# A change to a kernel

A Trainium2 kernel in raw Bass. Each change is traced through the code before it is run; then its result is given, and at the end why.

## The inputs

From the reference program:

~~~python
D_MODEL = 1024
BATCH = 1
SEQ = 512
DEPTH = 2
N_A_LAYERS = DEPTH // 2
N_B_LAYERS = DEPTH - N_A_LAYERS
D_FF = 4 * D_MODEL
NORM_EPS = 1e-6
CHUNK = 128
SGU_WIDTH = D_MODEL
SGU_GROUPS = 8
SGU_GROUP_DIM = SGU_WIDTH // SGU_GROUPS
N_HEADS = 16
N_KV_HEADS = 4
HEADS_PER_GROUP = N_HEADS // N_KV_HEADS
HEAD_DIM = D_MODEL // N_HEADS
CMP_BLOCK = 32
CMP_STRIDE = 16
CMP_HIDDEN = 4 * HEAD_DIM
SEL_BLOCK = 64
N_SELECT = 16
WINDOW = 512
Q_BLOCK = 16
N_BRANCH = 3
FORCE_SCORE = 1e4
DEPTH_2 = 1
D_MIX = D_MODEL
SB_HEADS = 8
SB_HEAD_DIM = 64
SB_WIDTH = SB_HEADS * SB_HEAD_DIM
DF_HEADS = 4
DF_HEAD_DIM = 64
DF_V_DIM = 2 * DF_HEAD_DIM
DF_QK_WIDTH = DF_HEADS * 2 * DF_HEAD_DIM
DF_WIDTH = DF_HEADS * DF_V_DIM
IN_COLS = 4 * SB_WIDTH + 2 * DF_QK_WIDTH + 2 * DF_WIDTH
BLOCK_Q = 128
EPS = 1e-6
_drawn_inputs = setup_inputs
def setup_inputs(seed=0):
    out = dict(first_inputs(seed))
    for name, value in second_inputs(seed + 1).items():
        if name != "x":
            out[name + "_2"] = value
    return out
def setup_inputs(seed=0):
    import zlib
    import numpy as np
    out = dict(_drawn_inputs(seed))
    spreads = {}
    factors = {'a_ln_b': 3.959,
     'cmp_b1': 6.476,
     'cmp_b2': 3.415,
     'norm_g_2': 8.0,
     'b_ada_2': 8.0,
     'q_norm_g_2': 8.0,
     'k_norm_g_2': 8.0,
     'lambda_q1_2': 4.761,
     'lambda_k1_2': 8.0,
     'lambda_q2_2': 64.0,
     'lambda_k2_2': 64.0,
     'subln_g_2': 36.606}
    for name, (base, spread) in spreads.items():
        noise = np.random.default_rng([zlib.crc32(name.encode()), seed]).standard_normal(out[name].shape)
        drawn = base * np.exp(spread * noise) if base else spread * noise
        out[name] = __import__('jax').numpy.asarray(drawn.astype(out[name].dtype))
    for name, factor in factors.items():
        out[name] = (out[name] * factor).astype(out[name].dtype)
    return out
~~~

## The kernel

This version passes the check below. Parts that the changes do not touch are left out, as marked.

~~~python
import math
import numpy as np
import concourse.bass as bass
from concourse import mybir
F32 = mybir.dt.float32
F32R = mybir.dt.float32r
BF16 = mybir.dt.bfloat16
ALU = mybir.AluOpType
ACT = mybir.ActivationFunctionType
AX_X = mybir.AxisListType.X
RADD = bass.bass_isa.ReduceOp.add
P = 128
T, D = 512, 1024
# ... lines 14 to 20 left out
HEADS, GROUPS, HD = 16, 4, 64
CMP, CMP_STRIDE, CMP_BLOCK = 31, 16, 32
LAM_INIT = 0.8 - 0.6 * math.exp(-0.3 * 0)
# ... lines 24 to 26 left out
Q_POS, Q_B2, Q_QG, Q_KG, Q_SUB, PAR2 = 0, 32, 33, 34, 35, 36
# ... lines 28 to 47 left out
SV_CHUNK, SG_CHUNK, DF_CHUNK, OUT_CHUNK = 48, 49, 50, 54
# ... lines 49 to 52 left out
def program(nc, x, c, ada_w, ada_b, norm_g, a_w_in, a_ln_g, a_ln_b, a_w_s, a_b_s, a_w_out, kv_ada_w,
# ... lines 54 to 57 left out
    def at(name, shape, dt, offset):
        return nc.alloc_sbuf_tensor_at(name, shape, dt, offset=offset)
# ... lines 60 to 63 left out
    X, _ = sb("X", [P, TT, D])
# ... lines 65 to 71 left out
    WH, o_w = sb("WH", [P, 4, 2048], F32R)
    MRAW, o_mraw = sb("MRAW", [P, 2, 4, 512])
    MACC, o_macc = sb("MACC", [P, 512])
    MROW, _ = sb("MROW", [P, 512])
    GB, _ = sb("GB", [P, 2, 512])
    GATE, o_gate = sb("GATE", [P, 3, D])
    RB, o_rb = sb("RB", [P, 2, 512])
    SQ, _ = sb("SQ", [P, 2, 512])
    sb("RK_END", [P, 32])
    IDENT, _ = sb("IDENT", [P, P])
    C1, _ = sb("C1", [P, PAR1])
    C02, _ = sb("C02", [P, P + PAR2])
    MCOL, _ = sb("MCOL", [P, P])
    AB, _ = sb("AB", [P, 2, 8])
    AB2, _ = sb("AB2", [P, 2, 8])
    SCT, _ = sb("SCT", [P, 2, 8])
    CS, _ = sb("CS", [P, 8])
    ST, _ = sb("ST", [P, 3, 8])
    EPST, _ = sb("EPST", [P, 1])
    GT, o_gt = sb("GT", [P, TT, GROUPS * 4 * 3])
    SM, _ = sb("SM", [P, 48])
    NS, _ = sb("NS", [P, 2, TT])
    ONES, _ = sb("ONES", [P, 1])
# ... lines 95 to 99 left out
    M3 = [at("M3a", [P, 4, 512], F32, o_w + 24576), at("M3b", [P, 4, 512], F32, o_y + 8192)]
# ... lines 101 to 114 left out
    VT = at("VT", [P, 2, TT, GROUPS * HD], F32, o_macc)
    RK = at("RK", [P, 2, 8, 130], F32, o_rb)
    CW1 = [at("CW1k", [P, 16, 256], F32, o_mraw), at("CW1v", [P, 16, 256], F32, o_hid)]
    w_at = [o_w]
    def scratch(name, shape, dt=F32):
        t = at(name, shape, dt, w_at[0])
        w_at[0] += -(-int(np.prod(shape[1:])) * 4 // 32) * 32
        assert w_at[0] <= o_w + 32768
# ... lines 123 to 126 left out
    W2K, W2V = scratch("W2K", [P, 2, 2, HD]), scratch("W2V", [P, 2, HD])
    B2V = scratch("B2V", [CMP, HD])
    KC = scratch("KC", [P, GROUPS, 2, 32], F32R)
    KCh, KCl = KC[:, :, 0, :], KC[:, :, 1, :]
    VC = scratch("VC", [P, GROUPS, 2 * HD])
    MD, IDB = scratch("MD", [P, P], BF16), scratch("IDB", [P, P], BF16)
    MCM = scratch("MCM", [P, TT, 32], BF16)
    assert w_at[0] <= o_w + 16384
    w_at[0] = o_w + 16384
# ... lines 136 to 139 left out
        ("SQT", o_hid), ("SKT", o_hid + 8192), ("SV", o_hid + 16384), ("SG", o_hid + 24576),
        ("DQ", o_y), ("DK", o_y + 8192), ("DG", o_mraw), ("DV", o_mraw + 8192))]
    SQT, SKT, SV, SG, DQ, DK, DG, DV = second
    SBH, SBL = at("SBH", [P, 4, T], F32R, o_hid), at("SBL", [P, 4, T], F32R, o_hid + 8192)
# ... lines 144 to 150 stand in the diff
    LOWER, LOWER_L = (at(n, [P, 768], dt, o_macc + 2048) for n, dt in (("LOWER", F32), ("LOWER_L", F32R)))
    LOWER_H = at("LOWER_H", [P, 640], F32R, o_macc + 5120)
    TRI, NON = (at(n, [P, P], F32R, o_rb + 2048 + 512 * i) for i, n in enumerate(("TRI", "NON")))
    MS, IDS = (at(n, [P, P], BF16, o_rb + 3072 + 256 * i) for i, n in enumerate(("MS", "IDS")))
# ... lines 155 to 165 left out
    def sem(name):
        return nc.alloc_semaphore(name)
    par1_in, par_in, ws_in, ln_in, bs_in = (sem(n) for n in ("par1_in", "par_in", "ws_in", "ln_in", "bs_in"))
    x_in = [sem(f"x_in{tt}") for tt in range(TT)]
    pool_c, ones_c = sem("pool_consts"), sem("ones")
    w_in = [sem(f"w_in{s}") for s in range(4)]
    w_hi, w_lo, w_used = sem("w_hi"), sem("w_lo"), sem("w_used")
    m_in = [sem("m_in0"), sem("m_in1")]
    m3_in, w_first, w_hi0 = [sem("m3_in0"), sem("m3_in1")], sem("w_first"), sem("w_hi_first_half")
    m_acc, m_red, m_c, m_post, gb_in = (sem(n) for n in ("m_acc", "m_red", "m_c", "m_post", "gb_in"))
    full, ev_a, ev_d = sem("full"), sem("ev_a"), sem("ev_d")
    tile_hi, tile_rdy = sem("tile_hi"), sem("tile_rdy")
    cols, act_c, coef = sem("cols"), sem("act_c"), sem("coef")
    n_sq, n_sd, n_rs, n_y, n_x, n_xn, n_full = (sem(n) for n in (
        "n_sq", "n_sd", "n_rs", "n_y", "n_x", "n_xn", "n_full"))
    coef0, x_raw, x_ev = sem("first_coefs"), sem("x_raw"), sem("x_scaled")
    mix_t, mix_w, mix_b, mix_e, mix_cr = (sem("mix_" + n) for n in (
        "turned", "weights", "bias", "bias_moved", "bias_ready"))
    relu_rdy, relu_sq = sem("relu_rdy"), sem("relu_sq")
    n_s1, n_bi, n_g1, n_ev, n_e2, t2_hi, t2_rdy = (sem(n) for n in (
        "n_first_sum", "n_first_bias", "n_first_gated", "n_turned", "n_turned2", "tile2_hi", "tile2_rdy"))
    ln_st, ln_sd, ln_v, mix_c = sem("ln_st"), sem("ln_sd"), sem("ln_v"), sem("mix_c")
    cw0_in, cw1_in = sem("cw0_in"), [sem("cw1_in0"), sem("cw1_in1")]
    cw_in, hc_f, hc_b, hc_r, kc_f, kc_r = (sem(n) for n in (
        "cw_in", "hc_full", "hc_bias", "hc_rdy", "kc_full", "kc_rdy"))
    k_hi, k_lo, kc_full32 = sem("k_hi"), sem("k_lo"), sem("kc_full32")
    vc_zero, vc_copies = sem("nsa_cmp_values_cleared"), sem("nsa_cmp_values_copied")
    a_sh, a_st, a_sc, a_mx, a_nm, a_ex, a_cs, a_rc = (sem("nsa_" + n) for n in (
# ... lines 194 to 201 stand in the diff
        "lam_in", "lam", "sq", "ss", "sd", "r", "n"))
    d_sl, d_sa, d_sb, d_sc, d_nm, d_ex, d_rc, d_nr, d_t, d_pt, d_pv, d_o = (sem("d_" + n) for n in (
        "slope", "staged_a", "staged_b", "scores", "negmax", "exp", "recip", "diff", "turned", "pt", "pv", "out"))
    d_sq, d_ss, d_sd, d_rs, d_on, d_ot, d_f = (sem("d_o_" + n) for n in (
        "sq", "ss", "sd", "rs", "on", "turned", "gated"))
    pool_passed, sync_passed = sem("pool_passed"), sem("sync_passed")
    out_rdy, out_done = sem("out_rdy"), sem("out_done")
    def cols_of(w, at_, n=512):
        return w.rearrange("(k p) n -> p k n", p=P)[:, :, bass.ds(at_, n)]
# ... lines 211 to 220 left out
    FF_MODS = (((), ((0, 0),), ((1, 0), (2, 0)), ((3, 0),), ((0, 1),), ((1, 1),), ((2, 1), (4, 0)), ((3, 1), (0, 2)),
                ((1, 2),), ((2, 2),), ((4, 1), (3, 2)), ((0, 3), (1, 3)), ((2, 3),), ((3, 3),), (), ()),
               ((), ((0, 0),), ((1, 0),), (), ((0, 1),), (), ((1, 1),), (), ((0, 2),), (), ((0, 3),), (), (), (), (), ()))
# ... lines 224 to 229 stand in the diff
        n = Count()
        def half_weight(w, col, u):
            src = w.rearrange("(k p) n -> p k n", p=P)[:, bass.ds(4 * (u % 2), 4), bass.ds(col, 512)]
# ... lines 233 to 246 left out
        def mod(which, chunk, gate=None):
# ... lines 248 to 267 left out
        def rows(dst, at_, src):
            k = src.shape[0]
            sp.dma_start(dst[at_:at_ + k, :], src).then_inc(par1_in if dst is PR1 else par_in, 16)
# ... lines 271 to 285 left out
        for half in range(2):
            s = slice(HD * half, HD * half + HD)
# ... lines 288 to 290 left out
        rows(PR2, Q_SUB, subln_g_2)
# ... lines 292 to 361 left out
        sp.dma_start(B2V[:], cmp_b2[1:2, :].to_broadcast([CMP, HD])).then_inc(cw_in, 16)
# ... lines 363 to 370 left out
        for i, v in enumerate((lambda_q1_2, lambda_q2_2, lambda_k1_2, lambda_k2_2)):
            sp.dma_start(LAM[:, i, :], v.to_broadcast([P, HD])).then_inc(lam_in, 16)
# ... lines 373 to 382 left out
    def pool_program(pool):
# ... lines 384 to 404 left out
        pool.tensor_tensor(flat(MIXC[:]), flat(MIXC[:]), flat(BS[:]), ALU.add).then_inc(mix_cr, 1)
# ... lines 406 to 425 left out
        def stage_hi(pair, e):
            s, q = slice(HD * e, HD * e + HD), 2 * (pair % 2) + e
# ... lines 428 to 431 left out
        def stage_lo(pair, e):
            s, o, q = slice(HD * e, HD * e + HD), slice(HD * (1 - e), HD * (1 - e) + HD), 2 * (pair % 2) + e
            pool.wait_ge(a_sh, 2 * pair + 2)
            pool.tensor_tensor(QS[o, q, :], QT[s, pair, :], QS[s, q, :].bitcast(F32), ALU.subtract).then_inc(a_st, 1)
            pool.wait_ge(a_st, 2 * pair + e + 1)
        def weights(u):
# ... lines 438 to 440 left out
            for at_, br_ in parts(u):
                w, c_ = PB[row(u) % 12][:, at_:at_ + L], 12 + 12 * (S % 2) + 6 * blk + 3 * e + 1 + br_
                pool.tensor_scalar(w, w, SM[:, c_:c_ + 1], None, ALU.mult).then_inc(a_ps, 1)
# ... lines 444 to 446 left out
        for pair in range(2):
# ... lines 448 to 451 left out
        pool.tensor_copy(VC[32:64, :, HD:2 * HD], VC[0:32, :, 0:HD]).then_inc(vc_copies, 1)
# ... lines 453 to 487 left out
        pool.tensor_copy(MB[:], MBF[:]).then_inc(pool_c, 1)
        pool.memset(BONE[:], 0.0).then_inc(pool_c, 1)
        pool.wait_ge(pool_c, 26)
# ... lines 491 to 496 stand in the diff
            s = slice(HD * e, HD * e + HD)
            o = slice(HD * (1 - e), HD * (1 - e) + HD)
            if h >= 2:
                pool.wait_ge(z_z, 2 * h - 2)
            pool.tensor_copy(ZK[o, 0, :], SKT[s, j, :]).then_inc(z_sk, 1)
# ... lines 502 to 507 stand in the diff
                s, c_ = slice(HD * e, HD * e + HD), slice(256 * half, 256 * half + 256)
                pool.tensor_copy(FQ[s, e, c_], DQ[s, head, c_]).then_inc(staged, 1)
                pool.wait_ge(staged, 3 * head + 1 + e)
            pool.tensor_scalar(SID[:, half, :], IDENT[:], SLP[:, head:head + 1], None, ALU.mult
                               ).then_inc(staged, 1)
            pool.wait_ge(staged, 3 * head + 3)
        pool.wait_ge(z_r, 3 * SB_HEADS)
        pool.memset(FQ[:], 0.0).then_inc(pool_c, 1)
        pool.wait_ge(pool_c, 29)
# ... lines 517 to 522 stand in the diff
                pool.wait_ge(d_sc, 8 * h - 4 + 4 * half)
                stage_df(half, h)
    SUPER, PER = 2 * KT, 7
    UNITS = PER * SUPER
    TURN_LAG, COPY_LAG, VALUES_LAG = 12, 14, 16
# ... lines 528 to 536 left out
        S, i, pair, qts, blk, br, e, L = unit(u)
        return ((0, 0), (L, 1)) if br is None else ((0, br),)
    def wide(u):
        S, i, pair, qts, blk, br, e, L = unit(u)
# ... lines 541 to 562 left out
    SB_BANK, SB_COL, SB_AT = (0, 1, 0, 2), (0, 0, P, 0), (0, 512, P, 768)
    SB_PART = ((0, 768, 0), (768, 1280, 1024))
# ... lines 565 to 567 left out
    def act_program(act):
# ... lines 569 to 593 left out
        def scaled(k, src, done):
            if k >= 2:
                act.wait_ge(tile_rdy, k - 1)
            act.activation(RB[:, k % 2, :], src, ACT.Identity, scale=AB[:, 0, k:k + 1],
# ... lines 598 to 742 left out
        def ff(second):
            def relu2(first_k):
                def evict(b, ps):
# ... lines 746 to 749 left out
                    act.activation(RB[:, k % 2, :], ps, ACT.Relu).then_inc(relu_rdy, 1)
                    act.wait_ge(relu_rdy, r + 1)
                    act.activation(HIDh[:, k, :], RB[:, k % 2, :], ACT.Square).then_inc(tile_hi, 1)
# ... lines 753 to 801 left out
        for j in range(2):
            for mo in range(2):
                act.wait_ge(hc_b, 4 * j + 2 * mo + 2)
                act.activation(HC[:, mo, :].rearrange("p (g c) -> p g c", c=CMP),
                               hidden(j, mo)[:, 1:129].rearrange("p (g c) -> p g c", c=32)[:, :, 0:CMP],
                               ACT.Gelu_apprx_tanh, bias=SM[:, 40 + 2 * j + mo:41 + 2 * j + mo]).then_inc(hc_r, 1)
            if j == 0:
                act.wait_ge(kc_f, 1)
                act.wait_ge(pool_c, 8)
                act.activation(KCF[:, :, 0:CMP], PS[:, 3, 0:GROUPS * CMP].rearrange("p (g c) -> p g c", c=CMP),
                               ACT.Identity,
                               bias=C02[:, P + Q_B2:P + Q_B2 + 1]).then_inc(kc_full32, 1)
        def exp(u):
            S, i, pair, qts, blk, br, e, L = unit(u)
            act.wait_ge(a_nm, u + 1)
            if i == 0:
                act.activation(PBC[S % 2][:], PBC[S % 2][:], ACT.Exp, scale=-1.0).then_inc(a_ex, 1)
# ... lines 819 to 822 left out
            for j, (at_, br_) in enumerate(parts(u)):
                c_ = 2 * (u % 4) + j
                a = act.activation(w[:, at_:at_ + L], PS[:, u % 3, at_:at_ + L], ACT.Exp, bias=SM[:, c_:c_ + 1],
                                   accum_out=SM[:, sums + br_:sums + br_ + 1])
            a.then_inc(a_ex, 1)
        def copy(u):
# ... lines 829 to 831 left out
            p = P if u % PER else HD
# ... lines 833 to 841 left out
        for t in range(UNITS + VALUES_LAG + 1):
# ... lines 843 to 846 left out
            S, at_ = (t - VALUES_LAG - PER) // PER, (t - VALUES_LAG) % PER
            if at_ == 0 and 0 <= S < SUPER:
# ... lines 849 to 860 left out
        def hi_two(u):
            if u % 2 == 0:
                act.wait_ge(w_used, u // 2)
            else:
                act.wait_ge(full, 4 * CHUNK_GROUP[(u - 3) // 2] + 4)
            hi(u)
        hi_two(2 * SG_CHUNK)
        chunk(to(lambda b: SV[:, b, :]), split=False)
        hi_two(2 * SG_CHUNK + 1)
        def sb_exp(h, part):
            f, t, _ = SB_PART[part]
            act.wait_ge(z_az, 2 * h + part + 1)
            act.activation(AZ[h % 2][:, f:t], AZ[h % 2][:, f:t], ACT.Exp).then_inc(z_e, 1)
        def sb_log(h, part):
            f, t, _ = SB_PART[part]
            act.wait_ge(z_e, 2 * h + part + 1)
            act.activation(AZ[h % 2][:, f:t], AZ[h % 2][:, f:t], ACT.Ln, bias=1.0).then_inc(z_l, 1)
        def sb_weights(h, i):
            b, f, t = ((1, 512, 768), (0, 0, 512), (2, 768, 1280))[i]
            act.wait_ge(z_r, 3 * h + i + 1)
            act.activation(AZ[h % 2][:, f:t], PS[:, 3 * (h % 2) + b, 0:t - f], ACT.Exp).then_inc(z_a, 1)
        def softplus_hi(h, part):
            f, t, _ = SB_PART[part]
            act.wait_ge(z_sp, 2 * h + part + 1)
            act.activation(SPH[h % 2][:, f:t], AZ[h % 2][:, f:t], ACT.Copy).then_inc(z_sh, 1)
        def lower_hi(h):
            act.wait_ge(z_c, 3 * h + 3)
            act.activation(LOWER_H[:], LOWER[:, 0:640], ACT.Copy).then_inc(z_ch, 1)
# ... lines 889 to 906 left out
                act.activation(DV[:, b, :], PS[:, 7, :], ACT.Copy).then_inc(ev_a, 1)
        def norm_root(i):
            act.wait_ge(dn_ss, i + 1)
# ... lines 910 to 917 stand in the diff
        for part in range(2):
            softplus_hi(0, part)
        gate_raw(1)
        lower_hi(0)
# ... lines 922 to 924 left out
        hi_two(2 * DF_CHUNK)
        gate_unit(3)
        hi_two(2 * DF_CHUNK + 1)
        n.group += 1
        for h in range(SB_HEADS):
            for i in range(3):
                sb_weights(h, i)
            if h < SB_HEADS - 1:
# ... lines 933 to 937 left out
            if h < SB_HEADS - 1:
                for part in range(2):
                    softplus_hi(h + 1, part)
            if h < SB_HEADS - 1:
                lower_hi(h + 1)
            for i in ((h,), (6, 7), ())[max(h - 5, 0)]:
                norm_root(i)
# ... lines 945 to 954 stand in the diff
        def df_exps(n_):
            for u in (2 * n_, 2 * n_ + 1):
                d = u % 6
# ... lines 958 to 961 left out
                act.activation(DB[d][:, 0:L], PS[:, u % 4, 0:L], ACT.Exp, bias=SM[:, u % 4:u % 4 + 1],
                               accum_out=SM[:, 4 + u % 4:5 + u % 4]).then_inc(d_ex, 1)
# ... lines 964 to 970 left out
        df_exps(1)
        for n_ in range(DF_STEPS + 1):
            if n_ + 2 < DF_STEPS:
# ... lines 974 to 979 stand in the diff
        act.wait_ge(d_ss, 4)
        act.activation(SM[:, 24:40], SM[:, 8:24], ACT.Sqrt, scale=1.0 / P, bias=EPST[:]).then_inc(d_sd, 1)
        for h in range(DF_HEADS):
# ... lines 983 to 987 left out
    def evict_raw(copy, done, b, ps):
        j = b // 2
        for e in range(2):
            h = 2 * (b % 2) + e
            two = ps[HD * e:HD * e + HD, :].rearrange("p (c m o) -> p o m c", m=8, o=2)
            for odd in range(2):
                last = copy(RK[HD * odd:HD * odd + HD, j, :, 1 + 32 * h:33 + 32 * h], two[:, odd])
# ... lines 995 to 997 left out
    PSF = PS[:].rearrange("p b n -> p (b n)")
    def column_of(m, count=1):
        at_ = 4 * (m == 8)
        return bank({6: 6, 7: 8, 8: 8, 9: 10}[m], 3)[:, at_:at_ + 4 * count]
    def dve_program(dve):
# ... lines 1003 to 1006 left out
        def lo(u, at_=None):
            dve.wait_ge(w_hi, at_ or u + 1)
            dve.tensor_tensor(WL[:, u % 4, 0:width(u)], RAW[:, u % 4, 0:width(u)],
                              WH[:, wslot(u), 0:width(u)].bitcast(F32), ALU.subtract).then_inc(w_lo, 1)
        def lo_half(u, i):
            s = slice(1024 * i, 1024 * i + 1024)
            dve.wait_ge(*((w_hi0, 1) if u == i == 0 else (w_hi, u + 1)))
            last = dve.tensor_tensor(WL[:, u % 4, s], RAW[:, u % 4, s], WH[:, u % 4, s].bitcast(F32), ALU.subtract)
# ... lines 1015 to 1017 left out
        def split_next():
            lo(2 * n.chunk + 2)
            lo(2 * n.chunk + 3)
        def mod_acc(vec, acc=MACC[:], after=None, part=range(KT), raw=None, m=None):
# ... lines 1022 to 1026 left out
            for k in part:
# ... lines 1028 to 1032 left out
                if k == 0:
                    dve.tensor_scalar(acc, src, vec[:, 0:1], None, ALU.mult).then_inc(m_acc, 1)
                else:
                    dve.wait_ge(m_acc, 8 * m + k)
                    dve.scalar_tensor_tensor(out=acc, in0=src, scalar=vec[:, k:k + 1], in1=acc,
                                             op0=ALU.mult, op1=ALU.add).then_inc(m_acc, 1)
        def mod_post(dst, gate=False):
            m = n.mod
            dve.wait_ge(m_red, m + 1)
            if gate:
                dve.wait_ge(gb_in, 32 * (n.gate + 1))
                dve.tensor_tensor(GB[:, 0, :], GB[:, 0, :], MROW[:], ALU.add).then_inc(m_c, 1)
# ... lines 1045 to 1047 left out
                else:
                    dve.tensor_tensor(dst, GB[:, 0, :], GB[:, 1, :], ALU.mult).then_inc(m_post, 1)
                n.gate += 1
            else:
                v = MROW[:].rearrange("p (a b) -> p a b", a=4)
                t = GB[:, 0, :].rearrange("p (a b) -> p a b", a=4)
                dve.tensor_tensor(t, v, IDENT[:, None, :].to_broadcast([P, 4, P]), ALU.mult).then_inc(m_c, 1)
                dve.wait_ge(m_c, m + 1)
                dve.tensor_reduce(dst, t, AX_X, ALU.add).then_inc(m_post, 1)
# ... lines 1057 to 1089 left out
        def head():
            def normed(tt):
# ... lines 1092 to 1094 left out
                dve.tensor_scalar(V[:, tt, :], X[:, tt, :], ST[:, 2, tt:tt + 1], None, ALU.mult).then_inc(n_xn, 1)
# ... lines 1096 to 1106 left out
            dve.tensor_copy(C02[:], PS[:, 5, 0:P + PAR2]).then_inc(ev_d, 1)
# ... lines 1108 to 1116 left out
            coefs(0, AB, 8, 0, C_NG, slice(0, 4)).then_inc(coef0, 1)
# ... lines 1118 to 1134 left out
            coefs(0, AB, 8, 0, C_NG, slice(4, 8)).then_inc(coef0, 1)
# ... lines 1136 to 1140 left out
        def norm(row, sets, from_psum, mods=()):
# ... lines 1142 to 1146 left out
            else:
                for tt in range(TT):
                    y = Y[:, tt, 0:512]
                    dve.wait_ge(n_s1, gated[0] + tt + 1)
                    dve.tensor_tensor(y, y, GATE[:, row, 0:512], ALU.mult).then_inc(n_g1, 1)
# ... lines 1152 to 1157 left out
            def add(tt):
                y = Y[:, tt, 512:1024]
                if not from_psum:
                    dve.wait_ge(full, 4 * tail + tt + 1)
                    dve.tensor_tensor(y, y, bank(tail, tt), ALU.add).then_inc(ev_d, 1)
            def gate_(tt):
                y = Y[:, tt, 512:1024]
                if from_psum:
                    dve.wait_ge(ev_a, freed(tail)[0] + tt + 1)
                    dve.tensor_tensor(y, bank(tail, tt), GATE[:, row, 512:1024], ALU.mult).then_inc(ev_d, 1)
                else:
                    dve.wait_ge(n_sq, sq[0] + 1)
                    dve.tensor_tensor(y, y, GATE[:, row, 512:1024], ALU.mult).then_inc(n_y, 1)
            def update(tt):
# ... lines 1172 to 1179 left out
                dve.scalar_tensor_tensor(out=X[:, tt, :], in0=Y[:, tt, :], scalar=ST[:, 2, tt:tt + 1],
                                         in1=X[:, tt, :], op0=ALU.mult, op1=ALU.add).then_inc(n_x, 1)
# ... lines 1182 to 1231 left out
        def split(src, dh, dl):
# ... lines 1233 to 1235 left out
            dve.tensor_tensor(dl, src, dh.bitcast(F32), ALU.subtract).then_inc(tile_rdy, 1)
# ... lines 1237 to 1243 left out
        def v_stats(i):
            def evict(b, ps):
                dve.wait_ge(ev_a, freed(n.group)[0] + b + 1)
                dve.bn_stats(LNS[:, b, i, :], V[:, b, 512 * i:512 * i + 512]).then_inc(ln_st, 1)
                if i == 1:
                    dve.wait_ge(ln_st, TT + 2 * b + 1)
                    dve.bn_aggr(SM[:, 2 * b:2 * b + 2], LNS[:, b].rearrange("p a b -> p (a b)")).then_inc(ln_st, 1)
# ... lines 1251 to 1260 left out
        for tt in range(TT):
            dve.tensor_scalar(V[:, tt, :], V[:, tt, :], SM[:, 2 * tt:2 * tt + 1], ST[:, 2, tt:tt + 1],
                              ALU.subtract, ALU.mult).then_inc(ln_v, 1)
        def mixed(k):
# ... lines 1265 to 1267 left out
            dve.scalar_tensor_tensor(out=s.rearrange("p (c t) -> p c t", c=TT),
# ... lines 1269 to 1271 left out
                                     op1=ALU.add).then_inc(mix_c, 1)
            dve.wait_ge(mix_c, 2 * k + 1)
            dve.wait_ge(ev_a, freed(g)[0] - 3 + k % 4)
            dve.tensor_tensor(UT[:, k, :], s, UT[:, k, :], ALU.mult).then_inc(mix_c, 1)
# ... lines 1276 to 1309 left out
        def mixer_out(row, sets, columns=False):
            def gated_half(b, ps):
                dve.wait_ge(m_post, n.mod)
                dve.wait_ge(ev_a, freed(n.group)[0] + b + 1)
                dve.tensor_tensor(Y[:, b, 0:512], ps, GATE[:, row, 0:512], ALU.mult).then_inc(ev_d, 1)
# ... lines 1315 to 1322 left out
        def ff(layer, sets):
            def relu2(first_k):
                def evict(b, ps):
# ... lines 1326 to 1329 left out
                    dve.scalar_tensor_tensor(out=SQ[:, k % 2, :], in0=RB[:, k % 2, :], scalar=1.0,
                                             in1=RB[:, k % 2, :], op0=ALU.mult, op1=ALU.mult).then_inc(relu_sq, 1)
                    dve.wait_ge(relu_sq, relus[0])
                    dve.wait_ge(tile_hi, his[0])
                    dve.tensor_tensor(HIDl[:, k, :], SQ[:, k % 2, :], HIDh[:, k, :].bitcast(F32),
                                      ALU.subtract).then_inc(tile_rdy, 1)
                    dve.sem_inc(ev_d, 1)
                return evict
            def add_y(q, i):
                def evict(b, ps):
# ... lines 1340 to 1343 left out
                    else:
                        dve.tensor_tensor(y, y, ps, ALU.add).then_inc(ev_d, 1)
# ... lines 1346 to 1384 left out
        def kv_br(br):
            def evict(b, ps):
                i = 2 * br + b
                if b < 2:
                    dve.wait_ge(k_hi, i + 1)
                    for e in range(2):
                        s, h = slice(HD * e, HD * e + HD), 2 * b + e
                        dve.tensor_tensor(KDl[s, br, h, :], ps[s, :], KDh[s, br, h, :].bitcast(F32),
                                          ALU.subtract).then_inc(k_lo, 1)
# ... lines 1394 to 1401 left out
        def hidden_bias(j, mo):
# ... lines 1403 to 1405 left out
            dve.tensor_tensor(b, ps[:, 0:1], C1[:, C_B1 + i:C_B1 + i + 1], ALU.add).then_inc(hc_b, 1)
            dve.wait_ge(hc_b, 2 * i + 1)
            dve.tensor_tensor(b, ps[:, 128:129], b, ALU.add).then_inc(hc_b, 1)
# ... lines 1409 to 1414 left out
        dve.tensor_tensor(KCl[:], KCF[:], KCh[:].bitcast(F32), ALU.subtract).then_inc(kc_r, 1)
        hidden_bias(1, 1)
        def compressed_values():
# ... lines 1418 to 1420 left out
            dve.tensor_tensor(VC[0:CMP, :, 0:HD], PS[0:CMP, 4, 0:GROUPS * HD].rearrange("p (g d) -> p g d", g=GROUPS),
                              B2V[:, None, :].to_broadcast([CMP, GROUPS, HD]), ALU.add).then_inc(kc_r, 1)
        def four(t):
            return t.rearrange("p (r c) -> p r c", r=4)
        def negmax(u):
            S, i, pair, qts, blk, br, e, L = unit(u)
            dve.wait_ge(a_sc, u + 1)
            if i == 0:
# ... lines 1429 to 1432 left out
                dve.tensor_reduce(w, two.rearrange("p r k c -> p r c k"), AX_X, ALU.add).then_inc(a_mx, 1)
                dve.wait_ge(a_mx, 2 * S + 1)
                dve.tensor_reduce(SM[:, 8:12], w, AX_X, ALU.max).then_inc(a_mx, 1)
                dve.wait_ge(a_mx, 2 * S + 2)
                dve.scalar_tensor_tensor(out=w, in0=SM[:, 8:12, None].to_broadcast([P, 4, 32]), scalar=FLOOR, in1=w,
                                         op0=ALU.max, op1=ALU.subtract).then_inc(a_nm, 1)
                return
            c_ = 2 * (u % 4)
            if br is None:
                m, v = SM[:, c_:c_ + 2], PS[:, u % 3, 0:2 * L].rearrange("p (h c) -> p h c", h=2)
            else:
                m, v = SM[:, c_:c_ + 1], PS[:, u % 3, 0:L]
# ... lines 1445 to 1450 left out
        def sums_of(S):
            return SM[:, 12 + 12 * (S % 2):24 + 12 * (S % 2)]
        def cmp_col(S):
            return sums_of(S).rearrange("p (r b) -> p r b", b=3)[:, :, 0:1]
        def cmp_sums(S):
            dve.wait_ge(a_ex, PER * S + 1)
            dve.tensor_reduce(cmp_col(S), four(PBC[S % 2][:]), AX_X, ALU.add).then_inc(a_cs, 1)
        def coefs_of(S):
# ... lines 1459 to 1466 left out
            dve.tensor_tensor(s_, GT[:, a:b + 1:b - a, 3 * head:3 * head + 6], s_, ALU.mult).then_inc(a_rc, 1)
        def weights(u):
            S, i, pair, qts, blk, br, e, L = unit(u)
            if i == 0:
                dve.wait_ge(a_rc, 3 * S + 3)
                dve.tensor_tensor(four(PBC[S % 2][:]), four(PBC[S % 2][:]), cmp_col(S).to_broadcast([P, 4, 32]),
                                  ALU.mult).then_inc(a_pc, 1)
                return
            w, c_ = weights_of(u)[:, 0:L], 6 * blk + 3 * e + 1 + br
            dve.tensor_scalar(w, w, sums_of(S)[:, c_:c_ + 1], None, ALU.mult).then_inc(a_pd, 1)
# ... lines 1477 to 1479 left out
        def out_lo(S):
            dve.wait_ge(a_oh, S + 1)
            dve.tensor_tensor(both(HIDl, S), PS[:, 6 + S % 2, 0:2 * P].rearrange("p (t c) -> p t c", c=P),
                              both(HIDh, S).bitcast(F32), ALU.subtract).then_inc(a_ol, 1)
        for t in range(UNITS + VALUES_LAG + 2):
# ... lines 1485 to 1493 left out
            S, at_ = (t - 8) // PER, (t - 8) % PER
            if 0 <= S < SUPER:
                if at_ == 0:
                    coefs_of(S)
                    weights(PER * S)
                elif at_ in (1, 4):
                    weights(PER * S + 3 * (at_ // 4 + 1))
# ... lines 1501 to 1503 left out
            if t == UNITS + 7:
                lo(2 * n.chunk)
# ... lines 1506 to 1509 left out
        lo(2 * n.chunk + 1)
# ... lines 1511 to 1514 left out
        lo(2 * SG_CHUNK)
        lo(2 * SG_CHUNK + 1)
        dve.tensor_scalar(SM[:, 40:41], C02[:, P + Q_QG:P + Q_QG + 1], 0.125, None, ALU.mult).then_inc(lam_c, 1)
        dve.wait_ge(lam_in, 64)
# ... lines 1519 to 1538 stand in the diff
            if h >= 1:
                dve.wait_ge(z_r, 3 * h)
            dve.tensor_copy(LOWER[:].rearrange("p (a b) -> p a b", a=2)[:, :, 0:P], sp[:, P:7 * P].rearrange("p (a b) -> p a b", a=2)[:, :, 0:P]
                            ).then_inc(z_c, 1)
            dve.tensor_tensor(LOWER[:, 512:640], sp[:, 640:768], sp[:, 0:P], ALU.add).then_inc(z_c, 1)
            dve.wait_ge(z_c, 3 * h + 2)
            dve.tensor_tensor(LOWER[:, P:384], sp[:, 256:512], LOWER[:, 384:640], ALU.add).then_inc(z_c, 1)
        def softplus_lo(h, part):
            f, t, _ = SB_PART[part]
            e = h % 2
            dve.wait_ge(z_sh, 2 * h + part + 1)
            if part == 0:
                dve.wait_ge(z_c, 3 * h + 3)
            dve.tensor_tensor(SPL[e][:, f:t], AZ[e][:, f:t], SPH[e][:, f:t].bitcast(F32), ALU.subtract
                              ).then_inc(z_sl, 1)
        def lower_lo(h):
            dve.wait_ge(z_ch, h + 1)
            dve.tensor_tensor(LOWER_L[:, 0:640], LOWER[:, 0:640], LOWER_H[:].bitcast(F32), ALU.subtract).then_inc(z_cl, 1)
        def sb_gate(h):
            e, j = h % 2, h // 2
            s = slice(HD * e, HD * e + HD)
            dve.wait_ge(z_pv, h + 1)
            if h >= 2:
                dve.wait_ge(z_ol, h - 1)
            ends = lambda t: t.rearrange("p (t c) -> p t c", c=P)[:, 0:TT:3, :]
# ... lines 1564 to 1576 stand in the diff
            dve.wait_ge(dn_sd, i + 1)
            dve.reciprocal(DSQ[i][:], DSQ[i][:]).then_inc(dn_r, 1)
            dve.wait_ge(dn_r, i + 1)
            dve.scalar_tensor_tensor(out=t, in0=t, scalar=gain, in1=DSQ[i][:], op0=ALU.mult, op1=ALU.mult
                                     ).then_inc(dn_n, 1)
        dve.wait_ge(pool_c, 28)
        for h in range(2):
            for part in range(2):
                minus_abs(h, part)
        for part in range(2):
            softplus(0, part)
        lower_sums(0)
# ... lines 1589 to 1603 stand in the diff
            if h < SB_HEADS - 1:
                softplus(h + 1, 1)
# ... lines 1606 to 1621 stand in the diff
        for _ in range(4):
            dve.sem_inc(tile_rdy, 1)
        n.group, n.chunk = 67, OUT_CHUNK
        def negmaxes(n_):
            for u in (2 * n_, 2 * n_ + 1):
                dve.wait_ge(d_sc, u + 1)
                dve.tensor_reduce(SM[:, u % 4:u % 4 + 1], PS[:, u % 4, 0:P * (n_ % TT + 1)], AX_X, ALU.max,
                                  negate=True).then_inc(d_nm, 1)
        def difference(n_):
# ... lines 1631 to 1635 left out
            dve.reciprocal(SM[:, r:r + 2], SM[:, a:a + 2]).then_inc(d_rc, 1)
            dve.wait_ge(d_rc, 2 * n_ + 1)
            dve.scalar_tensor_tensor(out=SM[:, 30 + n_ % 2:31 + n_ % 2], in0=SM[:, a:a + 1], scalar=SM[:, 41:42],
                                     in1=SM[:, r + 1:r + 2], op0=ALU.mult, op1=ALU.mult).then_inc(d_rc, 1)
            dve.wait_ge(d_rc, 2 * n_ + 2)
            dve.scalar_tensor_tensor(out=first[:, 0:L], in0=other[:, 0:L], scalar=SM[:, 30 + n_ % 2:31 + n_ % 2],
                                     in1=first[:, 0:L], op0=ALU.mult, op1=ALU.add).then_inc(d_nr, 1)
        def scaled_out(n_):
            i, r = n_ % TT, 8 + 2 * (n_ % 4)
# ... lines 1645 to 1658 stand in the diff
        for h in range(DF_HEADS):
            dve.wait_ge(d_sq, h + 1)
            dve.tensor_reduce(SM[:, 8 + 4 * h:12 + 4 * h], DB[h][:].rearrange("p (q d) -> p q d", q=TT), AX_X,
                              ALU.add).then_inc(d_ss, 1)
        dve.wait_ge(d_sd, 1)
        dve.reciprocal(SM[:, 8:24], SM[:, 24:40]).then_inc(d_rs, 1)
        dve.wait_ge(d_rs, 1)
        for h in range(DF_HEADS):
            t = DO[:, h, :].rearrange("p (q d) -> p q d", q=TT)
            dve.tensor_tensor(t, t, SM[:, 8 + 4 * h:12 + 4 * h][:, :, None].to_broadcast([P, TT, P]), ALU.mult
                              ).then_inc(d_on, 1)
        for h in range(DF_HEADS):
# ... lines 1671 to 1673 left out
            dve.scalar_tensor_tensor(out=DF[:, h % 2, :], in0=PS[:, h, :], scalar=SM[:, 43:44],
                                     in1=DG[:, h, :], op0=ALU.mult, op1=ALU.mult).then_inc(d_f, 1)
            his[0] += 1
            dve.wait_ge(tile_hi, his[0])
            dve.tensor_tensor(HTl[:, h + 4, :], DF[:, h % 2, :], HTh[:, h + 4, :].bitcast(F32), ALU.subtract
                              ).then_inc(tile_rdy, 1)
        n.tile += 8
        def add_out(i):
            def evict(b, ps):
                y, r, c_ = Y[:, b, 512 * i:512 * i + 512], X[:, b, 512 * i:512 * i + 512], slice(512 * i, 512 * i + 512)
                dve.wait_ge(full, 4 * n.group + b + 1)
                dve.tensor_tensor(y, ps, GATE[:, G_2, c_], ALU.mult).then_inc(ev_d, 1)
                dve.wait_ge(ev_d, freed(n.group)[1] + b + 1)
                dve.tensor_tensor(r, r, y, ALU.add).then_inc(out_rdy, 1)
# ... lines 1688 to 1690 left out
    def pe_program(pe):
# ... lines 1692 to 1709 left out
        def three(po, k, s, kind, th, tl, u, c_=slice(0, 512)):
# ... lines 1711 to 1915 left out
        for c_ in range(2):
# ... lines 1917 to 2106 left out
        def make_z(h):
            e, j = h % 2, h // 2
            own, other = slice(HD * e, HD * e + HD), slice(HD * (1 - e), HD * (1 - e) + HD)
            pe.wait_ge(z_sk, 2 * h + 2)
# ... lines 2111 to 2121 left out
            for b in (1, 2):
                pe.matmul(PS[:, 3 * e + b, 0:P], IDS[:], MS[:], start=False, stop=False, skip_group_check=True
                          ).then_inc(z_z, 1)
        def minus_sums(h):
            e = h % 2
            hi, lo = SPH[e], SPL[e]
            def add(m, b, c_, n_, src, at_):
                return pe.matmul(PS[:, 3 * e + b, c_:c_ + n_], m[:], src[:, at_:at_ + n_], start=False, stop=True,
                                 skip_group_check=True)
            pe.wait_ge(z_sl, 2 * h + 1)
# ... lines 2132 to 2137 left out
            pe.wait_ge(z_cl, h + 1)
# ... lines 2139 to 2141 left out
            pe.wait_ge(z_sl, 2 * h + 2)
# ... lines 2143 to 2147 left out
        def sb_values(h):
            a, bank_ = AZ[h % 2], 3 * (h % 2) + 1
            def outer(st, qt, start=False):
                at_ = SB_AT[3 - st] + P * (qt - st)
                return pe.matmul(PS[0:HD, bank_, P * qt:P * qt + P], SV[:, st, HD * h:HD * h + HD], a[:, at_:at_ + P],
                                 start=start, stop=False, skip_group_check=True)
            def inner(st, start=False):
                qt = max(st, 1)
                at_, n_ = SB_AT[3 - st] + P * (qt - st), P * (3 - qt)
# ... lines 2157 to 2178 left out
        for h in range(SB_HEADS):
# ... lines 2180 to 2191 left out
            if h < SB_HEADS - 2:
                pe.wait_ge(z_f, 2 * h + 2)
# ... lines 2194 to 2227 left out
        pe.wait_ge(z_f, 2 * SB_HEADS - 2)
# ... lines 2229 to 2231 left out
        pe.wait_ge(z_f, 2 * SB_HEADS)
        for n_ in range(DF_STEPS + 2):
# ... lines 2234 to 2284 left out
~~~

## The check

Each version is built for the chip and then run in the instruction-level simulator with its race detector on. The run must end, and the outputs must be finite and agree with the reference within bounds. A version can fail by a data race, a semaphore race, a deadlock, NaN or inf, wrong values, a read of memory that it has not written, or a refusal by the build. The simulator fills memory that was never written with NaN and refuses most reads of bytes that still belong to an earlier tile.

## Change 1, to the kernel above

~~~diff
--- before.py
+++ after.py
@@ -144,7 +144,6 @@
     DSQ = [at(f"DSQ{i}", [P, T], F32, o_mraw + 2048 * i if i < 7 else o_macc) for i in range(8)]
     LAM = at("LAM", [P, 4, HD], F32, o_macc)
     SLP = at("SLP", [P, 8], F32, o_gt)
-    SP_ = [at(f"SP{e}", [P, 1280], F32, o_w + 16384 + 5120 * e) for e in range(2)]
     AZ = [at("AZ0", [P, 1280], F32, o_w + 26624), at("AZ1", [P, 1280], F32, o_gate + 7168)]
     SPH = [at(f"SPH{e}", [P, 1280], F32R, o_w + 16384 + 5120 * e) for e in range(2)]
     SPL = [at("SPL0", [P, 1280], F32R, o_w + 26624), at("SPL1", [P, 1280], F32R, o_gate + 7168)]
@@ -194,8 +193,8 @@
         "staged_hi", "staged", "scores", "max", "negmax", "exp", "cmp_sums", "coef"))
     a_pc, a_pd, a_ps, a_t, a_pta, a_ptd, a_pv, a_oh, a_ol = (sem("nsa_" + n) for n in (
         "cmp_weights", "weights_dve", "weights_pool", "turned", "pt_act", "pt_dve", "pv", "out_hi", "out_lo"))
-    z_sk, z_z, z_rl, z_az, z_e, z_l, z_sp, z_sh, z_sl, z_c, z_ch, z_cl = (sem("sb_" + n) for n in (
-        "keys_staged", "z", "relu", "abs", "e", "log", "softplus", "softplus_hi", "softplus_lo", "lower", "lower_hi",
+    z_sk, z_z, z_az, z_e, z_l, z_sp, z_sh, z_sl, z_c, z_ch, z_cl = (sem("sb_" + n) for n in (
+        "keys_staged", "z", "abs", "e", "log", "softplus", "softplus_hi", "softplus_lo", "lower", "lower_hi",
         "lower_lo"))
     z_r, z_a, z_pv, z_f, z_oh, z_ol = (sem("sb_" + n) for n in ("rem", "a", "pv", "gated", "out_hi", "out_lo"))
     lam_in, lam_c, dn_sq, dn_ss, dn_sd, dn_r, dn_n = (sem("df_" + n) for n in (
@@ -224,6 +223,7 @@
     IN2 = (0, 1, 2, 3, 4, 5, 7, 6)
     SB_HEADS = 8
     DF_STEPS = DF_HEADS * TT
+    NORMED_LATE = {2: (0, 1), 4: (2, 3), 5: (4,), 6: (5,)}
     def norm_bank(i):
         return 6 if i < 7 else 0
     def sync_program(sp):
@@ -491,6 +491,13 @@
         for e in range(2):
             s = slice(HD * e, HD * e + HD)
             pool.memset(BONE[s, s], 1.0 / HD).then_inc(pool_c, 1)
+        def sb_split(h):
+            s, j = slice(HD * (h % 2), HD * (h % 2) + HD), h // 2
+            pool.wait_ge(z_f, 2 * h + 2)
+            pool.tensor_copy(SBH[s, j, :], RB[s, 0, :]).then_inc(z_oh, 1)
+            pool.wait_ge(z_oh, h + 1)
+            pool.tensor_tensor(SBL[s, j, :], RB[s, 0, :], SBH[s, j, :].bitcast(F32), ALU.subtract).then_inc(z_ol, 1)
+            pool.wait_ge(z_ol, h + 1)
         pool.wait_ge(ev_a, freed(61)[0])
         for h in range(SB_HEADS):
             e, j = h % 2, h // 2
@@ -502,6 +509,9 @@
             pool.wait_ge(z_sk, 2 * h + 1)
             pool.tensor_copy(ZK[o, 1, :], SQT[s, j, :]).then_inc(z_sk, 1)
             pool.wait_ge(z_sk, 2 * h + 2)
+            if h >= 2:
+                sb_split(h - 2)
+        sb_split(SB_HEADS - 2)
         def stage_df(half, head):
             staged = (d_sa, d_sb)[half]
             for e in range(2):
@@ -517,6 +527,7 @@
         pool.wait_ge(dn_n, 1)
         stage_df(0, 0)
         stage_df(1, 0)
+        sb_split(SB_HEADS - 1)
         pool.wait_ge(dn_n, 4)
         for h in range(1, DF_HEADS):
             for half in range(2):
@@ -910,8 +921,6 @@
             act.activation(DSQ[i][:], PS[:, norm_bank(i), :], ACT.Sqrt, bias=EPST[:]).then_inc(dn_sd, 1)
         for part in range(2):
             sb_exp(0, part)
-        act.wait_ge(lam_c, 3)
-        act.activation(SM[:, 34:36], SM[:, 32:34], ACT.Exp).then_inc(lam_c, 1)
         gate_raw(0)
         for part in range(2):
             sb_log(0, part)
@@ -945,10 +954,13 @@
             if h == SB_HEADS - 1:
                 act.wait_ge(ev_a, freed(n.group)[0] + 12)
                 act.activation(DG[:], DG[:], ACT.Silu)
-            if h % 2:
+            if h % 2 and h < SB_HEADS - 1:
                 hi_two(2 * DF_CHUNK + h + 1)
+            if h == SB_HEADS - 1:
+                act.wait_ge(lam_c, 3)
+                act.activation(SM[:, 34:36], SM[:, 32:34], ACT.Exp).then_inc(lam_c, 1)
             df_unit(2 * h + 1)
-            if h % 2:
+            if h % 2 and h < SB_HEADS - 1:
                 hi_two(2 * DF_CHUNK + h + 2)
         n.group, n.chunk = 67, OUT_CHUNK
         act.wait_ge(z_pv, SB_HEADS)
@@ -974,6 +986,8 @@
                 df_exps(n_ + 2)
             if n_ >= 1:
                 df_copy(n_ - 1)
+            if n_ in (4, 8):
+                hi_two(2 * OUT_CHUNK + n_ // 8)
         act.wait_ge(d_o, DF_STEPS)
         for h in range(DF_HEADS):
             act.activation(DB[h][:], DO[:, h, :], ACT.Square).then_inc(d_sq, 1)
@@ -1519,20 +1533,19 @@
         dve.tensor_tensor(LAM[:, 0:2, :], LAM[:, 0:2, :], LAM[:, 2:4, :], ALU.mult).then_inc(lam_c, 1)
         dve.wait_ge(lam_c, 2)
         dve.tensor_reduce(SM[:, 32:34], LAM[:, 0:2, :], AX_X, ALU.add).then_inc(lam_c, 1)
+        def z_of(h, part):
+            f, t, c_ = SB_PART[part]
+            return PSF[:, 1536 * (h % 2) + c_:1536 * (h % 2) + c_ + t - f]
         def minus_abs(h, part):
             f, t, c_ = SB_PART[part]
-            e, at_ = h % 2, 2 * h + part + 1
-            z = PSF[:, 1536 * e + c_:1536 * e + c_ + t - f]
-            dve.wait_ge(z_z, at_)
-            dve.tensor_scalar(SP_[e][:, f:t], z, 0.0, None, ALU.max).then_inc(z_rl, 1)
-            dve.wait_ge(z_rl, at_)
-            dve.scalar_tensor_tensor(out=AZ[e][:, f:t], in0=SP_[e][:, f:t], scalar=-2.0, in1=z,
-                                     op0=ALU.mult, op1=ALU.add).then_inc(z_az, 1)
+            dve.wait_ge(z_z, 2 * h + part + 1)
+            dve.tensor_scalar(AZ[h % 2][:, f:t], z_of(h, part), -0.0, None, ALU.bitwise_or).then_inc(z_az, 1)
         def softplus(h, part):
             f, t, _ = SB_PART[part]
             e = h % 2
             dve.wait_ge(z_l, 2 * h + part + 1)
-            dve.tensor_tensor(AZ[e][:, f:t], SP_[e][:, f:t], AZ[e][:, f:t], ALU.add).then_inc(z_sp, 1)
+            dve.scalar_tensor_tensor(out=AZ[e][:, f:t], in0=z_of(h, part), scalar=0.0, in1=AZ[e][:, f:t],
+                                     op0=ALU.max, op1=ALU.add).then_inc(z_sp, 1)
         def lower_sums(h):
             sp = AZ[h % 2]
             dve.wait_ge(z_sp, 2 * h + 1)
@@ -1564,13 +1577,6 @@
             out_ = PS[:, 3 * e + 1, :]
             dve.tensor_tensor(ends(RB[s, 0, :]), ends(out_[0:HD, :]), ends(SG[s, j, :]), ALU.mult).then_inc(z_f, 1)
             dve.tensor_tensor(RB[s, 0, P:384], out_[HD:P, P:384], SG[s, j, P:384], ALU.mult).then_inc(z_f, 1)
-        def sb_split(h):
-            s, j = slice(HD * (h % 2), HD * (h % 2) + HD), h // 2
-            dve.wait_ge(z_f, 2 * h + 2)
-            dve.tensor_copy(SBH[s, j, :], RB[s, 0, :]).then_inc(z_oh, 1)
-            dve.wait_ge(z_oh, h + 1)
-            dve.tensor_tensor(SBL[s, j, :], RB[s, 0, :], SBH[s, j, :].bitcast(F32), ALU.subtract
-                              ).then_inc(z_ol, 1)
         def normed_tile(i):
             t = (DQ, DK)[i // 4][:, i % 4, :]
             gain = (SM[:, 40:41], C02[:, P + Q_KG:P + Q_KG + 1])[i // 4]
@@ -1589,15 +1595,11 @@
         for part in range(2):
             softplus_lo(0, part)
         lower_lo(0)
-        dve.wait_ge(lam_c, 4)
-        dve.tensor_tensor(SM[:, 42:43], SM[:, 35:36], SM[:, 34:35], ALU.subtract).then_inc(lam_c, 1)
-        dve.tensor_scalar(SM[:, 43:44], C02[:, P + Q_SUB:P + Q_SUB + 1], 1.0 - LAM_INIT, None, ALU.mult
-                          ).then_inc(lam_c, 1)
-        dve.wait_ge(lam_c, 6)
-        dve.tensor_scalar(SM[:, 41:42], SM[:, 42:43], -LAM_INIT, None, ALU.add).then_inc(lam_c, 1)
         for i in range(2):
             lo(2 * DF_CHUNK + i)
         for h in range(SB_HEADS):
+            for i in (6, 7) if h == SB_HEADS - 1 else ():
+                normed_tile(i)
             if h < SB_HEADS - 1:
                 softplus(h + 1, 0)
             sb_gate(h)
@@ -1606,16 +1608,17 @@
                 lower_sums(h + 1)
                 for part in range(2):
                     softplus_lo(h + 1, part)
-            sb_split(h)
             if h < SB_HEADS - 1:
                 lower_lo(h + 1)
+            if h % 2 and h < SB_HEADS - 1:
+                lo(2 * DF_CHUNK + h + 1)
             if h < SB_HEADS - 2:
-                for part in range(2):
-                    minus_abs(h + 2, part)
-            if h % 2:
-                for i in range(1, 3):
-                    if h + i < SB_HEADS + 1:
-                        lo(2 * DF_CHUNK + h + i)
+                minus_abs(h + 2, 0)
+                if h % 2:
+                    lo(2 * DF_CHUNK + h + 2)
+                minus_abs(h + 2, 1)
+            for i in NORMED_LATE.get(h, ()):
+                normed_tile(i)
             for i in ((h,), (6, 7), ())[max(h - 5, 0)]:
                 normed_tile(i)
         dve.wait_ge(z_ol, SB_HEADS)
@@ -1645,14 +1648,22 @@
             dve.wait_ge(d_pv, n_ + 1)
             dve.tensor_scalar(DO[:, n_ // TT, P * i:P * i + P], PS[:, 6 + n_ % 2, 0:P], SM[:, r:r + 1], None, ALU.mult
                               ).then_inc(d_o, 1)
-        dve.wait_ge(lam_c, 7)
         negmaxes(0)
         negmaxes(1)
+        dve.wait_ge(lam_c, 4)
+        dve.tensor_tensor(SM[:, 42:43], SM[:, 35:36], SM[:, 34:35], ALU.subtract).then_inc(lam_c, 1)
+        dve.tensor_scalar(SM[:, 43:44], C02[:, P + Q_SUB:P + Q_SUB + 1], 1.0 - LAM_INIT, None, ALU.mult
+                          ).then_inc(lam_c, 1)
+        dve.wait_ge(lam_c, 6)
+        dve.tensor_scalar(SM[:, 41:42], SM[:, 42:43], -LAM_INIT, None, ALU.add).then_inc(lam_c, 1)
+        dve.wait_ge(lam_c, 7)
         for n_ in range(DF_STEPS + 3):
             if n_ < DF_STEPS:
                 difference(n_)
             if n_ + 2 < DF_STEPS:
                 negmaxes(n_ + 2)
+            if n_ == 5:
+                lo(2 * OUT_CHUNK)
             if n_ >= 3:
                 scaled_out(n_ - 3)
         lo(2 * n.chunk + 1)
~~~

### Trace

1. Hunks in order.
- SP_ (two [P,1280] buffers at o_w+16384) is dropped; SPH keeps those bytes.
- Semaphore z_rl is dropped.
- `NORMED_LATE = {2: (0, 1), 4: (2, 3), 5: (4,), 6: (5,)}` is added.
- Pool gains `sb_split` (RB to SBH and SBL; z_f, z_oh, z_ol), called for h-2 inside the head loop, for head 6 after it, and for head 7 after `stage_df(1, 0)`.
- ACT: the lambda Exp on SM[34:36] moves to h = 7. The h = 7 `hi_two` calls leave, and `hi_two(2 * OUT_CHUNK + n_ // 8)` comes at n_ = 4 and 8.
- DVE: `minus_abs` becomes one bitwise_or, PSUM to AZ. `softplus` rereads z from PSUM. `sb_split` goes. The lambda arithmetic moves after `negmaxes(1)`.
- DVE head loop: `normed_tile` for (6, 7) at the top of h = 7, the `lo` calls reordered, and a NORMED_LATE loop placed before the old normed loop. `lo(2 * OUT_CHUNK)` comes at n_ = 5.

2. `minus_abs`. The immediate -0.0 has bit pattern 0x80000000. In raw-bit mode an immediate is a raw 32-bit pattern (the Trainium skill, the page on DVE scalar operands and raw-bit mode), so, if the float -0.0 is passed on with those bits, z OR sign gives -|z|, which is what z - 2*max(z,0) gave. There is one PSUM input and an F32 output. Sizes agree: part 0 is 768 columns, part 1 is 512 from column 1024. z_az rises once per part, and `sb_exp` waits for 2h+part+1. The arithmetic holds.

3. `softplus` now computes max(z,0) + log term, with z from PSUM banks 3e to 3e+2. Could the tensor engine have accumulated onto z already? `minus_sums(h)` writes those banks only after `pe.wait_ge(z_sl, 2 * h + 1)`. `softplus_lo(h, 0)` waits z_sh, ACT's `softplus_hi` waits z_sp, and z_c, needed as 3h+3, requires `lower_sums`. Part 1 lies in bank 2. Does a first-part matmul touch bank 2 before softplus part 1 has read it? In the DVE stream `softplus(h + 1, 1)` comes before `lower_sums(h + 1)` and before `softplus_lo`. Part 0 of `softplus_lo` is issued after the part 1 softplus, whose z_sp is waited for by `softplus_hi` part 1. The individual adds are left out, so the exact bank 2 wait is not fully visible.

4. `sb_split` on the GpSimd engine reads and writes only RB, SBH and SBL, all SBUF. It waits `z_f, 2 * h + 2`, then z_oh, then z_ol. RB[s,0] is reused by head h+2, whose `sb_gate` has `dve.wait_ge(z_ol, h - 1)`, meaning head h-2 is split. For h = 7 that needs z_ol 6, from split(5), which Pool issues after ZK staging for head 7. That staging waits z_z 12, from `make_z(6)`. No cycle shows. SBH overlays SQT and SBL overlays SKT. split(h) follows z_f of h, later than its scores, and Pool's own reads of SQT[s, j] and SKT[s, j] for head h were waited through z_sk 2h+2. split(7) needs z_f 16 and stands after the z_r 24 and dn_n 1 waits; the DVE's `z_ol, SB_HEADS` wait stands after all its heads. It closes.

5. Lambda. lam_c is 3 after the DVE reduce, ACT makes 4 at h = 7, and the DVE makes 5 and 6, waits 6, makes 7, waits 7. The first use of SM[41] is `difference(0)`, after that wait. LAM at o_macc was consumed before DSQ[7] reuses those bytes at ACT h = 3. `negmaxes` does not need lambda.

6. Weight units. ACT at h = 1, 3, 5 casts DF units +2 to +7, and the DVE does `lo` h+1 and h+2 at the same heads. OUT_CHUNK is 54 and DF_CHUNK 50, so unit 108 is DF +8, formerly at h = 7, now cast at n_ = 4 with its `lo` at n_ = 5; 109 is cast at n_ = 8 with its `lo` at the tail. The counts match. The PE body that raises w_used is left out.

7. `normed_tile` calls. The old loop `for i in ((h,), (6, 7), ())[max(h - 5, 0)]` is still there, directly after the new one. By hand:
- h = 0: tile 0. h = 1: tile 1.
- h = 2: new loop gives 0, 1, then old gives 2.
- h = 3: tile 3. h = 4: 2, 3, then 4. h = 5: 4, then 5. h = 6: 5, then 6, 7.
- h = 7: 6, 7 at the top, then none.
Each of the eight tiles is normalised twice: 16 calls. Is there a guard in `normed_tile`? The printed body is `wait_ge(dn_sd, i + 1)`, reciprocal of DSQ[i] in place, `wait_ge(dn_r, i + 1)`, and t = t * gain * DSQ[i]. There is no guard. ACT's `norm_root(i)` runs once per tile, so nothing refreshes DSQ[i].

8. Values of the double call. First DSQ[i] becomes 1/sd and t becomes t*gain/sd. The second reciprocal returns sd, giving t*gain²: the normalisation is undone and the gain squared. Queries and keys of the differential attention change grossly; gain 8.0-scaled inputs do not hide it.

9. Ordering of the second call at h = 2, i = 0. dn_r is 2 or about to be, from tiles 0 and 1. The reciprocal of DSQ[0] raises it to 3. Then `dve.wait_ge(dn_r, 1)` is met by the very first increment, long ago, so it does not wait for the reciprocal just issued. The `scalar_tensor_tensor` following it reads DSQ[0] with nothing ordering it behind that write. The VectorE page of the Trainium skill says the DRAIN does not make a same-engine read-after-write safe, and that a consumer can see a stale tail. For tile 1 the wait is 2, met as well. These are the same engine's write and read of the same 2 KiB per partition, unordered by any semaphore.

10. Could another wait cover it? Between reciprocal and consumer only the dn_r wait stands. The intended count would be 3 there, but the code asks for 1. The old-loop tile 2 in the same pass asks for 3, also below its own increment, which is the fifth. From h = 2 on, these waits fall short of the reciprocal they guard on every schedule.

11. Ranking. The unordered DSQ[0] access at h = 2 comes first, with the race detector on, and is certain. The wrong Q and K values would be seen only at the output comparison. No deadlock arises, since extra increments only satisfy waits early. The forecast is a data race on DSQ in the repeated `normed_tile` calls, with wrong values behind it.

Verdict before the run: it fails with a data race (chance of passing: 2 in 100).

### Result

The version was refused by the build.

~~~text
AssertionError: tensor_scalar: the bit-vector op pair op0=bitwise_or, op1=bypass needs an integer dtype (int8/16/32 or uint8/16/32), got dt.float32 (the ISA's integer datapath dtype set, which the compiler back end checks at codegen)
  line 2272, in program: @block.vector
  line 2274, in _: dve_program(dve)
  line 1591, in dve_program: minus_abs(h, part)
  line 1542, in minus_abs: dve.tensor_scalar(AZ[h % 2][:, f:t], z_of(h, part), -0.0, None, ALU.bitwise_or).then_inc(z_az, 1)
~~~

## Trying a fix

The build stops in `minus_abs`: `tensor_scalar` pairs `op0=bitwise_or` with the default `op1=bypass`, and the integer datapath accepts no `dt.float32`. The added line gives it `z_of(h, part)`, a view of the F32 PSUM, and the F32 tile `AZ[h % 2]`. Step 2 checked the bits but not the operand dtype. Input and output must both be viewed as int32, and the sign mask given as the integer -2147483648, pattern 0x80000000. The views keep every byte address and keep the single instruction. Step 7 found a second fault, which the refusal hid: the old `normed_tile` loop still follows the `NORMED_LATE` loop, so each tile is normalised twice. The top of h = 7 and `NORMED_LATE` cover all eight tiles once, so the old DVE loop has to go.

~~~diff
--- before.py
+++ after.py
@@ -1540,5 +1540,6 @@
             f, t, c_ = SB_PART[part]
             dve.wait_ge(z_z, 2 * h + part + 1)
-            dve.tensor_scalar(AZ[h % 2][:, f:t], z_of(h, part), -0.0, None, ALU.bitwise_or).then_inc(z_az, 1)
+            dve.tensor_scalar(AZ[h % 2][:, f:t].bitcast(mybir.dt.int32), z_of(h, part).bitcast(mybir.dt.int32),
+                              -2147483648, None, ALU.bitwise_or).then_inc(z_az, 1)
         def softplus(h, part):
             f, t, _ = SB_PART[part]
@@ -1619,6 +1620,4 @@
                 minus_abs(h + 2, 1)
             for i in NORMED_LATE.get(h, ()):
-                normed_tile(i)
-            for i in ((h,), (6, 7), ())[max(h - 5, 0)]:
                 normed_tile(i)
         dve.wait_ge(z_ol, SB_HEADS)
~~~

Both tensors of the OR now have an integer dtype, so the named refusal should end, and its result is -|z| when the integer mask is kept as raw bits. Removing the old loop makes `dn_r` rise once per tile in the order 0 to 7, so every wait counts its own reciprocal. The main risks are the encoding of the immediate and left-out waits that protect DSQ, which shares bytes with DG and DV. A pass is more likely than not. Chance of passing: 66 in 100.

The patched version passed the check.

The run confirms that both edits together build and pass; it was not run on a chip. The integer views cure the refusal, and every printed part of the change's aim stays: one instruction in `minus_abs`, with `softplus` rereading z. No run tested the removal of the old `normed_tile` loop alone, so the harm of the second calls is read from the code and not proven.

## Why change 1 failed

The rule comes from the assertion: on VectorE a bit-vector op needs integer tensor operands, whatever the bit pattern of its immediate. `AZ` is declared `[P, 1280], F32`, and `z_of` slices `PSF` without a cast. The assertion is raised while `dve_program` is traced, at its first call of `minus_abs`, before any instruction runs.

The earlier code was outside the rule: it used only arithmetic ops, `ALU.max`, then `ALU.mult` with `ALU.add`, which may take F32 operands.

The integer mask holds the bits of -0.0, so the patched instruction sets the sign bit and yields -|z| in the same bytes. The semaphore counts of `z_az` stay as they were. The patch therefore cures the fault for the check.

On a chip. The build refuses this version, so no program exists and nothing reaches a chip.

The trace in hindsight. Step 2 went wrong. It noted "an F32 output" and closed with "The arithmetic holds"; it never asked whether `ALU.bitwise_or` may take float operands. The `F32` in the declaration of `AZ`, and the missing `.bitcast` on that line, showed the question to ask.

Step 11 then called the DSQ race first, though a build refusal precedes any run. The double calls of steps 7 to 10 are really in the failing code, but the refusal masked them, and no run showed their effect. The patched version leaves one call per tile.

Step 4 also erred in a detail: `z_z` gains two per head, so 12 is reached after `make_z(5)`, not `make_z(6)`.

To carry over. When a change swaps float arithmetic for a bitwise op on VectorE, check the dtype of every tensor operand as written at the call and look for an integer bitcast, besides checking the bit pattern of the immediate.
